# A change to a kernel

A Trainium2 kernel in raw Bass. Each change is traced through the code before it is run; then its result is given, and at the end why.

## The inputs

From the reference program:

~~~python
D_MODEL = 1024
BATCH = 1
SEQ = 1024
DEPTH = 1
CHUNK = 64
Q_BLOCK = 128
SB_HEADS = 8
SB_HEAD_DIM = 64
SB_WIDTH = SB_HEADS * SB_HEAD_DIM
HG_HEADS = 4
HG_HEAD_DIM = 128
HG_WIDTH = HG_HEADS * HG_HEAD_DIM
N_BRANCHES = 2
IN_COLS = 3 * SB_WIDTH + 4 * HG_WIDTH + N_BRANCHES * D_MODEL
N_EXPERTS = 64
TOP_K = 8
N_GROUPS = 8
TOPK_GROUPS = 4
EXPERT_DIM = 256
SHARED_DIM = 256
ROUTED_SCALE = 2.5
DISPATCH_BLOCK = 256
N_MOD = 6
EPS = 1e-6
kernel_name = 'chunk_causal_sb_hgrn2_moe_block'
_drawn_inputs = setup_inputs
def setup_inputs(seed: int = 0) -> dict:
    key = jax.random.key(seed)
    ks = jax.random.split(key, 22)
    f32 = jnp.float32
    L, D = DEPTH, D_MODEL
    def nrm(k, shape, scale):
        return jax.random.normal(k, shape, f32) * scale
    return {
        'x': nrm(ks[0], (BATCH, SEQ, D), 1.0),
        'c': nrm(ks[1], (BATCH, D), 1.0),
        'w_ada': nrm(ks[2], (L, D, N_MOD * D), 0.5 * D ** -0.5),
        'b_ada': nrm(ks[3], (L, N_MOD * D), 0.02),
        'norm1_g': 1.0 + nrm(ks[4], (L, D), 0.02),
        'w_in': nrm(ks[5], (L, D, IN_COLS), D ** -0.5),
        'sb_q_norm_g': 1.0 + nrm(ks[6], (L, SB_HEAD_DIM), 0.02),
        'sb_k_norm_g': 1.0 + nrm(ks[7], (L, SB_HEAD_DIM), 0.02),
        'hg_lb_logits': nrm(ks[8], (DEPTH + 1, HG_WIDTH), 0.1),
        'hg_norm_g': 1.0 + nrm(ks[9], (L, HG_HEAD_DIM), 0.02),
        'w_branch_sb': nrm(ks[10], (L, SB_WIDTH, D), SB_WIDTH ** -0.5),
        'w_branch_hg': nrm(ks[11], (L, HG_WIDTH, D), HG_WIDTH ** -0.5),
        'w_out': nrm(ks[12], (L, D, D), D ** -0.5),
        'norm2_g': 1.0 + nrm(ks[13], (L, D), 0.02),
        'w_router': nrm(ks[14], (L, D, N_EXPERTS), D ** -0.5),
        'router_bias': nrm(ks[15], (L, N_EXPERTS), 0.01),
        'w_e_gate': nrm(ks[16], (L, N_EXPERTS, D, EXPERT_DIM), D ** -0.5),
        'w_e_up': nrm(ks[17], (L, N_EXPERTS, D, EXPERT_DIM), D ** -0.5),
        'w_e_down': nrm(ks[18], (L, N_EXPERTS, EXPERT_DIM, D), EXPERT_DIM ** -0.5),
        'w_s_gate': nrm(ks[19], (L, D, SHARED_DIM), D ** -0.5),
        'w_s_up': nrm(ks[20], (L, D, SHARED_DIM), D ** -0.5),
        'w_s_down': nrm(ks[21], (L, SHARED_DIM, D), SHARED_DIM ** -0.5),
    }
def setup_inputs(seed=0):
    import zlib
    import numpy as np
    out = dict(_drawn_inputs(seed))
    spreads = {}
    factors = {'norm1_g': 4.263,
     'sb_q_norm_g': 23.255,
     'sb_k_norm_g': 25.587,
     'hg_lb_logits': 7.787,
     'hg_norm_g': 6.083,
     'norm2_g': 7.397,
     'router_bias': 5.227}
    for name, (base, spread) in spreads.items():
        noise = np.random.default_rng([zlib.crc32(name.encode()), seed]).standard_normal(out[name].shape)
        drawn = base * np.exp(spread * noise) if base else spread * noise
        out[name] = __import__('jax').numpy.asarray(drawn.astype(out[name].dtype))
    for name, factor in factors.items():
        out[name] = (out[name] * factor).astype(out[name].dtype)
    return out
~~~

## The kernel

This version passes the check below. Parts that the changes do not touch are left out, as marked.

~~~python
from contextlib import ExitStack
import concourse.bass as bass
import concourse.mybir as mybir
F32 = mybir.dt.float32
F32R = mybir.dt.float32r
BF16 = mybir.dt.bfloat16
I32 = mybir.dt.int32
U32 = mybir.dt.uint32
ALU = mybir.AluOpType
ACT = mybir.ActivationFunctionType
AX = mybir.AxisListType.X
P = 128
BANK = 512
EPS = 1e-6
RING = 6
LAG_S, LAG_O = 3, 3
BIG = 3.0e38
def build_program(nc, x, c, w_ada, b_ada, norm1_g, w_in, sb_q_norm_g, sb_k_norm_g, hg_lb_logits,
                  hg_norm_g, w_branch_sb, w_branch_hg, w_out, norm2_g, w_router, router_bias,
                  w_e_gate, w_e_up, w_e_down, w_s_gate, w_s_up, w_s_down, out):
    T, D = x.shape[1], x.shape[2]
    KD = D // P
    TT = T // P
    SBW, HGW = w_branch_sb.shape[1], w_branch_hg.shape[1]
    DH = sb_q_norm_g.shape[1]
    HEADS_HG = HGW // P
    PAIRS = SBW // P
    CH = 64
    NCH = T // CH
    NE, _, FE = w_e_gate.shape[1:]
    TOPK, NG = 8, 8
    GE = NE // NG
    TOPG = 4
    SCALE_R = 2.5
    NTILES = (T * TOPK + NE * (P - 1)) // P
    SLOT_TILES = P
    assert NTILES < SLOT_TILES and D == 1024 and T == 1024
    col = {"sq": 0, "sk": SBW, "v": 2 * SBW, "f": 3 * SBW, "i": 3 * SBW + HGW,
           "q": 3 * SBW + 2 * HGW, "g": 3 * SBW + 3 * HGW, "gs": 3 * SBW + 4 * HGW,
           "gh": 3 * SBW + 4 * HGW + D}
    ctx = ExitStack()
    with ctx:
        def sb(name, shape, dt=F32):
            return ctx.enter_context(nc.sbuf_tensor(name, shape, dt))
        def sem(name):
            return ctx.enter_context(nc.semaphore(name))
        def over(name, off, size, dt=F32R):
            with ExitStack() as freed:
                if off:
                    freed.enter_context(nc.sbuf_tensor(f"{name}_pad", [P, off], F32))
                return freed.enter_context(nc.sbuf_tensor(name, [P, size], dt))
        A_HT, A_O, A_QK, A_VI, A_HG, A_W = 0, 8192, 16384, 24576, 32768, 45056
        gu_parts = [over(f"gate_up_parts{b}", A, 8192) for b, A in enumerate((A_HG, A_O))]
        xg_hi_mem, xg_lo_mem = over("rows_high", A_HT + 2048, 2048), over("rows_low", A_W, 2048)
        gu_raw = [over(f"gate_up{b}", A_QK + 6144 * b, 4096, F32) for b in range(2)]
        arena = sb("arena", [P, 49152])
        def part(off, *shape, of=arena):
            n = 1
            for s in shape:
                n *= s
            flat = of[:, off:off + n]
            if len(shape) == 1:
                return flat
            names = "abcd"[:len(shape)]
            kw = {names[i]: shape[i] for i in range(1, len(shape))}
            return flat.rearrange(f"p ({' '.join(names)}) -> p {' '.join(names)}", **kw)
        hT = part(A_HT, KD, T)
        xt = part(A_O, TT, D)
        ada_w = [part(A_HG + 4096 * q, KD, BANK) if q < 3 else part(A_VI, KD, BANK) for q in range(4)]
        qT, kT = part(A_QK, PAIRS, T), part(A_QK + 4096, PAIRS, T)
        tok_w = {"i": part(A_QK, KD, BANK), "v": part(A_QK + 4096, KD, BANK)}
        tok_out = {"v": part(A_VI, TT, BANK), "i": part(A_VI + 4096, TT, BANK)}
        vtok, itok = tok_out["v"], tok_out["i"]
        chunk_w = [part(A_W + 1024 * r, KD, P) for r in range(4)]
        hgb = [{nm: part(A_HG + 6144 * b + 1024 * i, T) for i, nm in
                enumerate(("qs", "ks", "qg", "kl", "ktok", "sg"))} for b in range(2)]
        o_sb, o_hg = part(A_O, PAIRS, T), part(A_O + 4096, HEADS_HG, T)
        states = part(A_O, NCH, P)
        sc_hg = part(A_O + 2048, BANK)
        o_raw = part(A_O + 2560, T)
        a_e = [part(A_HG + 512 * r, BANK) for r in range(2)]
        a_nlk = [part(A_HG + 1024 + 512 * r, BANK) for r in range(4)]
        a_lb = [part(A_HG + 3072 + 512 * r, BANK) for r in range(4)]
        a_p = [part(A_HG + 5120 + 512 * r, BANK) for r in range(4)]
        a2_sum = [part(A_HG + 7168 + BANK * r, BANK) for r in range(2)]
        mod = part(A_HG + 8192, 4, D)
        gate1b, shift2b, scale2b, gate2b = (mod[:, i, :] for i in range(4))
        a2_w = part(A_W, KD, BANK)
        mg_w = [{"gs": part(A, KD, P), "gh": part(A + 1024, KD, P),
                 "bs": part(A + 2048, 4, P), "bh": part(A + 2560, 4, P)} for A in (A_W, A_HG)]
        mg_t = [[part(A_HG + 6144 + 1024 * r + 512 * i, BANK) for i in range(2)] for r in range(2)]
        mT = part(A_QK, KD, T)
        wo = part(A_VI, KD, D)
        x2 = part(A_HT, TT, D)
        g2b = part(A_W + 3072, D)
        h2row = [part(A_W + 1024 + 1024 * r, D) for r in range(2)]
        out_t = [part(A_W + 3072 + 512 * r, BANK) for r in range(2)]
        h2T = part(A_O, KD, T)
        ws_gu = part(A_HG, KD, 2 * FE)
        ws_d = part(A_HG + 4096, 2, D)
        a_sh = part(A_HG + 6144, 2, T)
        eqb = part(A_VI + 4096, TT, TOPK, NE)
        r_ = [part(A_W + 512 * i, TT, NE) for i in range(8)]
        r_sco, r_cho, r_cm, r_mask, r_gate, r_m8, r_sl, r_x = r_
        r_pm = part(A_VI + 4096, TT + 1, NE)
        e_gu = [part(0, KD, 2 * FE, of=gu_raw[b]) for b in range(2)]
        e_d = [part(A_QK + 6144 * b + 4096, 2, D) for b in range(2)]
        xg = [part(A_HT + 1024 * b, D) for b in range(2)]
        xg_hi = [part(1024 * b, KD, P, of=xg_hi_mem) for b in range(2)]
        xg_lo = [part(1024 * b, KD, P, of=xg_lo_mem) for b in range(2)]
        gu_hi = [part(0, KD, 2 * FE, of=g) for g in gu_parts]
        gu_lo = [part(4096, KD, 2 * FE, of=g) for g in gu_parts]
        e_s = [part(A_HT + 4096 + 256 * b, FE) for b in range(2)]
        e_a = [part(A_HT + 4608 + 256 * b, FE) for b in range(2)]
        e_aT = [part(A_HT + 5120 + 256 * b, 2, P) for b in range(2)]
        e_y = [part(A_HT + 6144 + 1024 * b, D) for b in range(2)]
        shb = part(A_VI + 4096, 2, BANK)
        ident, later, before, ones, blk = (sb(n, [P, P]) for n in ("ident", "later", "before", "ones", "blk"))
        causal = sb("causal", [P, CH])
        scanm = sb("scanm", [P, NCH, CH], BF16)
        tmp = sb("tmp", [P, 2 * T])
        T1, T2 = tmp[:, 0:T], tmp[:, T:2 * T]
        sqx = sb("sqx", [P, BANK])
        sq_t = [part(A_O + 3584, BANK), sqx[:, :]]
# ... lines 125 to 139 left out
        wr = T2[:, BANK:BANK + KD * NE].rearrange("p (k n) -> p k n", k=KD)
        tab = tmp[:, 0:2 * P].rearrange("p (i c) -> p i c", c=2)
        tabi = tmp[:, 256:256 + P].bitcast(I32)
        eid_i = tmp[:, 384:384 + P].bitcast(I32)
        need_i = tmp[:, 512:512 + P].bitcast(I32)
        gat_idx = [tmp[:, 640 + b:641 + b].bitcast(I32) for b in range(2)]
        sca_idx = [tmp[:, 642 + b:643 + b].bitcast(I32) for b in range(2)]
# ... lines 147 to 150 left out
        ps = [ctx.enter_context(nc.psum_tensor(f"ps{b}", [P, BANK], F32)) for b in range(8)]
        h2_d = nc.dram_tensor("h2_rows", (T, D), F32, kind="Internal").ap()
        tab_d = nc.dram_tensor("slot_table", (P * SLOT_TILES, 2), F32, kind="Internal").ap()
# ... lines 154 to 182 left out
        mask_ready, eid_ready = sem("mask_ready"), sem("eid_ready")
        eidtab_ready = sem("eidtab_ready")
        pay_ready, pad_out, scat_out, tab_in = sem("pay_ready"), sem("pad_out"), sem("scat_out"), sem("tab_in")
        tabi_ready = sem("tabi_ready")
        acc_half, acc_out, zero_ready = sem("acc_half"), sem("acc_out"), sem("zero_ready")
        ew_in = [[sem(f"ew_in{b}_{i}") for i in range(3)] for b in range(2)]
        staged = sem("indices_staged")
        pool_turn, sp_turn = sem("pool_turn"), sem("sp_turn")
        xg_zero = sem("xg_zeroed")
        xg_in = [sem(f"xg_in{b}") for b in range(2)]
        xt_ps, xt_hi, xt_lo = sem("xT_in_psum"), sem("xT_high_parts"), sem("xT_low_parts")
        w_hi, w_lo = sem("gate_up_high_parts"), sem("gate_up_low_parts")
        gu_ps, silu_sb, act_sb = sem("gate_up_in_psum"), sem("silu_done"), sem("act_done")
        at_ps, at_sb = sem("aT_in_psum"), sem("aT_in_sbuf")
        y_ps, y_sb = sem("y_in_psum"), sem("y_in_sbuf")
        y_out = [sem(f"y_out{b}") for b in range(2)]
        jobs, where = [], {}
        def job(*j):
            where[j] = len(jobs)
            jobs.append(j)
        job("ada")
        for half in range(2):
            for k in range(KD):
# ... lines 206 to 209 left out
        def proj(kind, cc, half):
            if half == 0:
                chunks.append((kind, cc))
            job("pj", kind, cc, half)
            if kind in ("sq", "sk"):
                pend.append(("qn", kind, cc, half))
                if len(pend) > 1:
                    job(*pend.pop(0))
        spare = [("pt", "v", t) for t in range(TT)] + [(kind, cc, half) for kind in ("sq", "sk")
                                                       for cc in range(PAIRS) for half in range(2)]
        def fill(count):
            for _ in range(count):
                if spare:
                    f = spare.pop(0)
                    if f[0] == "pt":
                        job(*f)
                    else:
                        proj(*f)
# ... lines 228 to 258 left out
        NS = len(steps)
# ... lines 260 to 296 left out
        def emptier(j):
            k = j[0]
            if k == "tr1":
                return "A" if j[1] % 2 else "V"
            if k == "pt":
                return "A" if j[2] % 2 else "V"
            if k == "mg":
                return "A" if j[1] in ("gs", "gh") else "V"
            if k == "o":
                return ""
            return "A" if k in ("pj", "oh", "tr2", "rt", "sg") else "V"
# ... lines 308 to 320 left out
        def bank(n):
            return ps[slot_of[n] % RING]
        def wait_emptied(eng, n):
            if emptier(jobs[n]) == "A":
                eng.wait_ge(act_evac, a_count[n + 1])
            else:
                eng.wait_ge(dve_evac, v_count[n + 1])
        def wait_filled(eng, *j):
            eng.wait_ge(filled, where[j] + 1)
        def bc(ap, shape):
            return ap.to_broadcast(shape)
# ... lines 332 to 335 left out
        def _(sp):
            def small(dst, src):
                sp.dma_start(dst, src).then_inc(small_in, 16)
# ... lines 339 to 372 left out
            def load_merge(dc):
                w = mg_w[dc % 2]
                for kind in ("gs", "gh"):
                    c0 = col[kind] + P * dc
                    sp.dma_start(w[kind], w_in_v[:, :, c0:c0 + P]).then_inc(mg_in[dc % 2], 16)
                for kind, src in (("bs", w_branch_sb), ("bh", w_branch_hg)):
                    sp.dma_start(w[kind], src[0].rearrange("(k p) n -> p k n", p=P)[:, :, P * dc:P * dc + P]
                                 ).then_inc(mg_in[dc % 2], 16)
# ... lines 381 to 404 left out
            sp.dma_start(out[T:T + P, :], zrow).then_inc(acc_out, 16)
            sp.wait_ge(eidtab_ready, 1)
            e_view = {0: w_e_gate[0].rearrange("e (p k) n -> p e k n", k=KD),
                      1: w_e_up[0].rearrange("e (p k) n -> p e k n", k=KD),
                      2: w_e_down[0].rearrange("e (p k) n -> p e k n", k=2)}
            def expert_of(i):
                return (sp.value_load(eid_i[0:1, bass.ds(i, 1)], min_val=0, max_val=NE - 1),
                        sp.value_load(need_i[0:1, bass.ds(i, 1)], min_val=0, max_val=1))
            def load(part_no, dst, e, need, b):
                src = e_view[part_no][:, bass.ds(e, 1), :, :].rearrange("p e k n -> p (e k) n")
                sp.dma_start(dst, src, cond=(need > 0)).then_inc(ew_in[b][part_no], 16)
            def load_gate_up(i, b, split=None):
                e, need = expert_of(i)
                if split is not None:
                    sp.wait_ge(w_lo, split)
                    sp.sem_inc(sp_turn, 1)
                load(0, e_gu[b][:, :, 0:FE], e, need, b)
                load(1, e_gu[b][:, :, FE:2 * FE], e, need, b)
            def load_down(i, b, read=None):
                e, need = expert_of(i)
                if read is not None:
                    sp.wait_ge(y_ps, read)
                    sp.sem_inc(sp_turn, 1)
                load(2, e_d[b], e, need, b)
            for b in range(2):
                load_gate_up(b, b)
                load_down(b, b)
            for t in range(TT):
                sp.wait_ge(acc_half, 2 * t + 2)
                sp.dma_start(out[P * t:P * t + P, :], x2[:, t, :]).then_inc(acc_out, 16)
            for b in range(2):
                load_gate_up(2 + b, b, 4 * (b + 1))
            with sp.Fori(0, NTILES // 2 - 1) as pair:
                i = 2 * pair
                for b in range(2):
                    load_gate_up(i + (b + 4), b, 4 * i + (4 * b + 12))
                    load_down(i + (b + 2), b, 2 * i + (2 * b + 2))
            load_down(NTILES - 1, 0, 2 * NTILES - 4)
            for b in range(2):
                for part_no in range(3):
                    tiles = (NTILES + 1) // 2 - (part_no == 2 and b)
                    sp.wait_ge(ew_in[b][part_no], 16 * tiles)
                sp.wait_ge(y_out[b], 16 * ((NTILES + 1 - b) // 2))
        @block.tensor
        def _(pe):
            def mm(o, l, r, start, stop, skip=False):
                return pe.matmul(o, l, r, start=start, stop=stop, skip_group_check=skip)
            pe.wait_ge(const_ready, 1)
            for n, j in enumerate(jobs):
                kind = j[0]
                if slot_of[n] >= RING:
                    wait_emptied(pe, ring_jobs[slot_of[n] - RING])
                pb = bank(n)
                if kind == "ada":
                    pe.wait_ge(ada_slice, 4 * KD)
                    for m in range(2):
                        for k in range(KD):
                            last = mm(pb[:, KD * m + k:KD * m + k + 1], tmp[:, D * m + k:D * (m + 1):KD],
                                      ones[:, 0:1], True, True)
                elif kind == "tr1":
# ... lines 465 to 608 left out
                elif kind == "cnt":
                    last = mm(pb[:, 0:NE], ones[:, :], r_pm[:, TT, :], True, True)
                elif kind == "eid":
                    pe.wait_ge(eid_ready, 1)
                    last = mm(pb[0:1, 0:P], eidc[:, :], ident[:, :], True, True)
                elif kind == "sd":
                    _, t, half = j
                    wait_emptied(pe, where["su", 1, 1])
                    for f in range(2):
                        last = mm(pb[:, :], a_sh[:, f, P * t:P * t + P], ws_d[:, f, BANK * half:BANK * half + BANK],
                                  f == 0, f == 1)
                last.then_inc(filled, 1)
            def turn_rows(i, b, first=False):
                pe.wait_ge(xg_in[b], (i - b) * 8 + 16)
                if not first:
                    pe.wait_ge(xt_lo, 2 * i)
                for kh in range(2):
                    for q in range(4):
                        last = pe.transpose(ps[kh][:, P * q:P * q + P], xg[b][:, 4 * kh + q:D:KD], ident[:, :])
                    last.then_inc(xt_ps, 1)
            def gate_up(i, b):
                pe.wait_ge(xt_lo, 2 * i + 2)
                pe.wait_ge(w_lo, 4 * i + 4)
                for k in range(KD):
                    o = ps[2 + b][:, :]
                    mm(o, xg_hi[b][:, k, :], gu_hi[b][:, k, :], k == 0, False)
                    mm(o, xg_hi[b][:, k, :], gu_lo[b][:, k, :], False, False)
                    last = mm(o, xg_lo[b][:, k, :], gu_hi[b][:, k, :], False, k == KD - 1)
                last.then_inc(gu_ps, 1)
            def turn_act(i, b):
                pe.wait_ge(act_sb, i + 1)
                for k in range(2):
                    last = pe.transpose(ps[4][:, P * k:P * k + P], e_a[b][:, k:FE:2], ident[:, :])
                last.then_inc(at_ps, 1)
            def down(i, b, y_before):
                pe.wait_ge(at_sb, i + 1)
                pe.wait_ge(ew_in[b][2], (i - b) * 8 + 16)
                for half in range(2):
                    if y_before is not None:
                        pe.wait_ge(y_sb, y_before + (half + 1))
                    for k in range(2):
                        last = mm(ps[5 + half][:, :], e_aT[b][:, k, :], e_d[b][:, k, BANK * half:BANK * half + BANK],
                                  k == 0, k == 1)
                    last.then_inc(y_ps, 1)
            wait_emptied(pe, len(jobs) - 1)
            turn_rows(0, 0, True)
            gate_up(0, 0)
            turn_rows(1, 1)
            gate_up(1, 1)
            turn_act(0, 0)
            turn_rows(2, 0)
            down(0, 0, None)
            gate_up(2, 0)
            turn_act(1, 1)
            turn_rows(3, 1)
            down(1, 1, 0)
            with pe.Fori(1, NTILES // 2) as pair:
                i = 2 * pair
                for b in range(2):
                    gate_up(i + (b + 1), 1 - b)
                    turn_act(i + b, b)
                    turn_rows(i + (b + 2), b)
                    down(i + b, b, 2 * i + (2 * b - 2))
            turn_act(NTILES - 1, 0)
            down(NTILES - 1, 0, 2 * NTILES - 4)
        @block.scalar
        def _(act):
            chain = [0]
            def step(ins):
                chain[0] += 1
                ins.then_inc(act_chain, 1)
                act.wait_ge(act_chain, chain[0])
            tables = [None]
            def A(out_, in_, func, **kw):
                if func in (ACT.Ln, ACT.Exp):
                    if tables[0] != "ln_exp":
                        act.preload_act_table_set("natural_log_exp_and_others")
                    tables[0] = "ln_exp"
                elif func not in (ACT.Square, ACT.Identity, ACT.Abs):
                    tables[0] = func
                return act.activation(out_, in_, func, **kw)
            def rsqrt_guess(r, v, add):
                step(A(r, v, ACT.Ln, bias=add))
                return A(r, r, ACT.Exp, scale=-0.5)
            def row_rsqrt(t):
                rsqrt_guess(rsq[:, t:t + 1], ss[:, t:t + 1], eps_c[:, 0:1]).then_inc(row_guess, 1)
# ... lines 695 to 705 left out
            def hg_step(ins):
                hs[0] += 1
                ins.then_inc(hg_a, 1)
            for n, j in enumerate(jobs):
# ... lines 710 to 720 left out
                elif kind == "pt" and mine:
                    act.copy(tok_out[j[1]][:, j[2], :], pb[:, :]).then_inc(act_evac, 1)
                elif kind == "pj":
                    _, which, cc, half = j
# ... lines 725 to 746 left out
                    else:
# ... lines 748 to 753 left out
                        step(A(sq_t[half], pb[:, :], ACT.Square))
                        act.copy(dst[:, cc, sl], pb[:, :]).then_inc(act_evac, 1)
                elif kind in ("qn", "on"):
                    act.wait_ge(filled, n + 1)
# ... lines 758 to 762 left out
                elif kind == "oh":
# ... lines 764 to 766 left out
                    if h >= 1 and half == 0:
                        act.wait_ge(hg_done, h)
                    act.copy(o_raw[:, sl], pb[:, :]).then_inc(act_evac, 1)
                elif kind == "z":
                    m = j[1]
# ... lines 772 to 790 left out
                elif kind == "o" and j[1] in turn_last:
                    act.wait_ge(filled, n + 1)
                    turn = turn_last.index(j[1])
                    act.copy(o_sb[:, turn // 2, BANK * (turn % 2):BANK * (turn % 2) + BANK],
                             ps[6 + turn % 2][:, :]).then_inc(o_evac, 1)
                elif kind == "mg" and mine:
                    _, which, dc, half = j
# ... lines 798 to 808 left out
                elif kind == "tr2":
                    _, t, kh = j
                    act.copy(h2T[:, 4 * kh:4 * kh + 4, P * t:P * t + P],
                             pb[:, :].rearrange("p (k t) -> p k t", k=4)).then_inc(act_evac, 1)
                elif kind == "rt":
                    A(r_sco[:, j[1], :], pb[:, 0:NE], ACT.Exp, scale=-1.0).then_inc(act_evac, 1)
                elif kind == "sg":
                    _, f, half = j
                    A(a_sh[:, f, BANK * half:BANK * half + BANK], pb[:, :], ACT.Silu).then_inc(act_evac, 1)
            def silu(i, b, reuse):
                act.wait_ge(gu_ps, i + 1)
                if reuse:
                    act.wait_ge(act_sb, i - 1)
                A(e_s[b], ps[2 + b][:, 0:FE], ACT.Silu).then_inc(silu_sb, 1)
            def move_xT(i, b, reuse):
                if reuse:
                    act.wait_ge(gu_ps, i - 1)
                for kh in range(2):
                    act.wait_ge(xt_ps, 2 * i + (kh + 1))
                    act.copy(xg_hi[b][:, 4 * kh:4 * kh + 4, :],
                             ps[kh][:, :].rearrange("p (k t) -> p k t", k=4)).then_inc(xt_hi, 1)
            def weights_hi(i, b, reuse):
                if reuse:
                    act.wait_ge(gu_ps, i - 1)
                for part_no in range(2):
                    act.wait_ge(ew_in[b][part_no], (i - b) * 8 + 16)
                for q in range(4):
                    act.copy(gu_hi[b][:, 2 * q:2 * q + 2, :], e_gu[b][:, 2 * q:2 * q + 2, :]).then_inc(w_hi, 1)
            act.wait_ge(acc_out, 16 * (TT + 1))
            weights_hi(0, 0, False)
            move_xT(0, 0, False)
            weights_hi(1, 1, False)
            silu(0, 0, False)
            move_xT(1, 1, False)
            weights_hi(2, 0, True)
            silu(1, 1, False)
            move_xT(2, 0, True)
            weights_hi(3, 1, True)
            silu(2, 0, True)
            move_xT(3, 1, True)
            with act.Fori(1, NTILES // 2) as pair:
                i = 2 * pair
                for b in range(2):
                    weights_hi(i + (b + 2), b, True)
                    silu(i + (b + 1), 1 - b, True)
                    move_xT(i + (b + 2), b, True)
        @block.vector
        def _(dve):
            chain = [0]
            def step(ins):
                chain[0] += 1
                ins.then_inc(dve_chain, 1)
                dve.wait_ge(dve_chain, chain[0])
            def refine(r, v, add, t):
                step(dve.scalar_tensor_tensor(t, v, add, r, ALU.add, ALU.mult))
                step(dve.tensor_tensor(t, t, r, ALU.mult))
                step(dve.tensor_scalar(t, t, -0.5, 1.5, ALU.mult, ALU.add))
                return dve.tensor_tensor(r, r, t, ALU.mult)
            dve.wait_ge(const_ready, 1)
            dve.wait_ge(small_in, 16 * 10)
            mx, e0, e1, a1 = (lbx[:, i, :] for i in range(4))
            step(dve.tensor_tensor(mx, lbl[:, 0, :], lbl[:, 1, :], ALU.max))
            step(dve.tensor_tensor(e0, lbl[:, 0, :], mx, ALU.subtract))
            dve.tensor_tensor(e1, lbl[:, 1, :], mx, ALU.subtract).then_inc(lb_diff, 1)
            dve.wait_ge(lb_exp, 1)
            step(dve.tensor_tensor(e1, e0, e1, ALU.add))
# ... lines 875 to 877 left out
            step(dve.tensor_tensor(e0, e0, a1, ALU.add))
            step(dve.tensor_scalar(gk[:, :], gk[:, :], float(DH) ** 0.5, None, ALU.mult))
            step(dve.tensor_scalar(gn[:, :], gn[:, :], float(P) ** 0.5, None, ALU.mult))
            half_p, odd_p = pos_i[:, 0:1], pos_i[:, 1:2]
            step(dve.tensor_copy(half_p, piota[:, :]))
# ... lines 883 to 893 left out
            for q in range(4):
                for k in range(KD):
# ... lines 896 to 898 left out
                    if k == 0:
                        dve.tensor_scalar(u, w, cs, None, ALU.mult).then_inc(ada_slice, 1)
                    else:
                        dve.wait_ge(ada_slice, KD * q + k)
# ... lines 903 to 930 left out
            def decay_of(h):
                return decay2[:, h % 2, :]
            def fan(instructions):
                for ins in instructions:
                    chain[0] += 1
                    ins.then_inc(dve_chain, 1)
                dve.wait_ge(dve_chain, chain[0])
            V = dve.tensor_tensor
            four = lambda ap: ap.rearrange("p t (i j) -> p t i j", j=NG)
            def second_norm(t):
                rs, row = rsq[:, TT + t:TT + t + 1], h2row[t % 2]
                dve.wait_ge(row_guess, TT + t + 1)
                step(refine(rs, ss[:, TT + t:TT + t + 1], D * EPS, rst[:, :]))
                if t >= 2:
                    wait_filled(dve, "tr2", t - 2, 1)
                    dve.wait_ge(h2_out[t % 2], 16 * (t // 2))
                step(dve.scalar_tensor_tensor(row, x2[:, t, :], rs, scale2b, ALU.mult, ALU.mult))
                V(row, row, shift2b, ALU.add).then_inc(h2_ready, 1)
# ... lines 949 to 990 left out
            def slots(n, pb):
                ni, nf, tend, base = rsm[:, 5, :].bitcast(I32), rsm[:, 6, :], rsm[:, 7, :], rsm[:, 8, :]
                dve.tensor_scalar(ni, pb[:, 0:NE], float(P - 1), None, ALU.add).then_inc(dve_evac, 1)
                wait_emptied(dve, n)
                step(dve.tensor_scalar(ni, ni, 7, None, ALU.arith_shift_right))
# ... lines 996 to 1023 left out
            def expert_table(n, pb):
                dve.tensor_scalar(eid_i[0:1, :], pb[0:1, 0:P], float(NE - 1), None, ALU.min).then_inc(dve_evac, 1)
                wait_emptied(dve, n)
                step(dve.memset(need_i[0:1, 0:2], 1))
                V(need_i[0:1, 2:P], eid_i[0:1, 2:P], eid_i[0:1, 0:P - 2], ALU.not_equal).then_inc(eidtab_ready, 1)
            for n, j in enumerate(jobs):
                kind = j[0]
# ... lines 1031 to 1103 left out
                elif kind == "z":
# ... lines 1105 to 1117 left out
                    ins.then_inc(nlk_ready, 1)
                    dve.scalar_tensor_tensor(lb, pb[:, c0:BANK], 0.0, e, ALU.min, ALU.subtract).then_inc(dve_evac, 1)
                elif kind == "s":
                    m = j[1]
                    c0 = steps[m][5]
                    lb = a_lb[m % 4][:, c0:BANK]
                    wait_emptied(dve, where["z", m])
                    dve.tensor_tensor(lb, lb, pb[:, c0:BANK], ALU.subtract).then_inc(dve_evac, 1)
                    b, k = m // A2_STEPS, m % A2_STEPS
                    if k < KD:
                        acc, w, cs = a2_sum[b % 2], a2_w[:, k, :], sc_col[:, k:k + 1]
                        if k == 0:
                            dve.wait_ge(silu_c, 1)
                            dve.wait_ge(a2_in, 16 * (b + 1))
                            dve.tensor_scalar(acc, w, cs, None, ALU.mult).then_inc(a2_slice, 1)
                        else:
                            dve.wait_ge(a2_slice, KD * b + k)
# ... lines 1135 to 1183 left out
                    wait_emptied(dve, n)
                    dve.tensor_tensor(xs, xs, t_, ALU.add).then_inc(acc_half, 1)
            dve.wait_ge(tab_in, 16)
            dve.tensor_copy(tabi, tab[:, :, 0]).then_inc(tabi_ready, 1)
            def product(i, b, reuse):
                dve.wait_ge(silu_sb, i + 1)
                if reuse:
                    dve.wait_ge(at_ps, i - 1)
                dve.tensor_tensor(e_a[b], e_s[b], ps[2 + b][:, FE:2 * FE], ALU.mult).then_inc(act_sb, 1)
            def move_aT(i, b, reuse):
                dve.wait_ge(at_ps, i + 1)
                if reuse:
                    dve.wait_ge(y_ps, 2 * i - 2)
                dve.tensor_copy(e_aT[b], ps[4][:, 0:2 * P].rearrange("p (k t) -> p k t", k=2)).then_inc(at_sb, 1)
            def scale_y(i, b, gate, reuse):
                if reuse:
                    dve.wait_ge(y_out[b], (i - b) * 8)
                for half in range(2):
                    dve.wait_ge(y_ps, 2 * i + (half + 1))
                    sl = slice(BANK * half, BANK * half + BANK)
                    dve.scalar_tensor_tensor(e_y[b][:, sl], ps[5 + half][:, :], gate, gate2b[:, sl],
                                             ALU.mult, ALU.mult).then_inc(y_sb, 1)
            def rows_lo(i, b):
                for kh in range(2):
                    dve.wait_ge(xt_hi, 2 * i + (kh + 1))
                    dve.tensor_tensor(xg_lo[b][:, 4 * kh:4 * kh + 4, :],
                                      ps[kh][:, :].rearrange("p (k t) -> p k t", k=4),
                                      xg_hi[b][:, 4 * kh:4 * kh + 4, :].bitcast(F32), ALU.subtract
                                      ).then_inc(xt_lo, 1)
            def weights_lo(i, b):
                for q in range(4):
                    dve.wait_ge(w_hi, 4 * i + (q + 1))
                    ks = slice(2 * q, 2 * q + 2)
                    dve.tensor_tensor(gu_lo[b][:, ks, :], e_gu[b][:, ks, :], gu_hi[b][:, ks, :].bitcast(F32),
                                      ALU.subtract).then_inc(w_lo, 1)
            dve.wait_ge(acc_out, 16 * (TT + 1))
            weights_lo(0, 0)
            rows_lo(0, 0)
            weights_lo(1, 1)
            product(0, 0, False)
            rows_lo(1, 1)
            weights_lo(2, 0)
            move_aT(0, 0, False)
            product(1, 1, False)
            rows_lo(2, 0)
            scale_y(0, 0, tab[:, 0, 1:2], False)
            weights_lo(3, 1)
            move_aT(1, 1, False)
            product(2, 0, True)
            rows_lo(3, 1)
            scale_y(1, 1, tab[:, 1, 1:2], False)
            with dve.Fori(1, NTILES // 2) as pair:
                i = 2 * pair
                for b in range(2):
                    weights_lo(i + (b + 2), b)
                    move_aT(i + b, b, True)
                    product(i + (b + 1), 1 - b, True)
                    rows_lo(i + (b + 2), b)
                    scale_y(i + b, b, tab[:, bass.ds(i + b, 1), 1], True)
            move_aT(NTILES - 1, 0, True)
            scale_y(NTILES - 1, 0, tab[:, NTILES - 1, 1:2], True)
        @block.gpsimd
        def _(pool):
            chain = [0]
            def step(ins):
                chain[0] += 1
                ins.then_inc(pool_chain, 1)
                pool.wait_ge(pool_chain, chain[0])
            def select(ap, pattern, cm, op, fill):
                step(pool.affine_select(out=ap, in_=ap, pattern=pattern, compare_op=op, fill=fill, base=0,
                                        channel_multiplier=cm))
# ... lines 1255 to 1263 left out
            for h in range(2):
                r = slice(CH * h, CH * h + CH)
                step(pool.memset(blk[r, r], 1.0))
                select(causal[r, :], [[1, CH]], -1, ALU.is_ge, 0.0)
# ... lines 1268 to 1326 left out
            for s in range(TT * TOPK):
                if s % TOPK == 0:
                    pool.wait_ge(pay_ready, s // TOPK + 1)
                pool.indirect_dma_start(out=tab_d, out_offset=bass.IndirectOffsetOnAxis(ap=rowi[:, s:s + 1], axis=0),
                                        in_=pay[:, s, :], in_offset=None).then_inc(scat_out, 16)
            pool.wait_ge(scat_out, 16 * TT * TOPK)
            pool.dma_start(tab, tab_d.rearrange("(p i) c -> p i c", p=P)).then_inc(tab_in, 16)
            pool.wait_ge(tabi_ready, 1)
            pool.wait_ge(acc_out, 16 * (TT + 1))
# ... lines 1336 to 1341 left out
            def gather(i, b, col_ap, count):
                pool.tensor_copy(gat_idx[b], col_ap).then_inc(staged, 1)
                pool.wait_ge(staged, count)
                pool.sem_inc(pool_turn, 1)
                pool.indirect_dma_start(out=xg[b], out_offset=None, in_=h2_d,
                                        in_offset=bass.IndirectOffsetOnAxis(ap=gat_idx[b].bitcast(U32), axis=0),
                                        bounds_check=T - 1, oob_is_err=False).then_inc(xg_in[b], 16)
            def scatter(i, b, col_ap, count, reuse):
                if reuse:
                    pool.wait_ge(y_out[b], (i - b) * 8)
                pool.tensor_copy(sca_idx[b], col_ap).then_inc(staged, 1)
                pool.wait_ge(staged, count)
                pool.wait_ge(y_sb, 2 * i + 2)
                if reuse or b:
                    pool.wait_ge(y_out[1 - b], i * 8 + 8 * b)
                pool.sem_inc(pool_turn, 1)
                pool.indirect_dma_start(out=out, out_offset=bass.IndirectOffsetOnAxis(ap=sca_idx[b].bitcast(U32), axis=0),
                                        in_=e_y[b], in_offset=None, compute_op=ALU.add).then_inc(y_out[b], 16)
            for i in range(4):
                if i >= 2:
# ... lines 1362 to 1375 left out
_INS = ["x", "c", "w_ada", "b_ada", "norm1_g", "w_in", "sb_q_norm_g", "sb_k_norm_g", "hg_lb_logits", "hg_norm_g",
        "w_branch_sb", "w_branch_hg", "w_out", "norm2_g", "w_router", "router_bias", "w_e_gate", "w_e_up",
        "w_e_down", "w_s_gate", "w_s_up", "w_s_down"]
def kernel(**inputs):
# ... lines 1380 to 1385 left out
    for name in _INS:
        a = _np.ascontiguousarray(inputs[name])
        arrays[f"in_{name}"] = a
        args.append(nc.dram_tensor(f"in_{name}", a.shape, _mybir.dt.from_np(a.dtype), kind="ExternalInput").ap())
    _, t, d = inputs["x"].shape
    args.append(nc.dram_tensor("out_rows", (t + 128, d), _mybir.dt.float32, kind="ExternalOutput").ap())
# ... lines 1392 to 1395 left out
~~~

## The check

Each version is built for the chip and then run in the instruction-level simulator with its race detector on. The run must end, and the outputs must be finite and agree with the reference within bounds. A version can fail by a data race, a semaphore race, a deadlock, NaN or inf, wrong values, a read of memory that it has not written, or a refusal by the build. The simulator fills memory that was never written with NaN and refuses most reads of bytes that still belong to an earlier tile.

## Change 1, to the kernel above

~~~diff
--- before.py
+++ after.py
@@ -51,8 +51,11 @@
                 return freed.enter_context(nc.sbuf_tensor(name, [P, size], dt))
         A_HT, A_O, A_QK, A_VI, A_HG, A_W = 0, 8192, 16384, 24576, 32768, 45056
         gu_parts = [over(f"gate_up_parts{b}", A, 8192) for b, A in enumerate((A_HG, A_O))]
-        xg_hi_mem, xg_lo_mem = over("rows_high", A_HT + 2048, 2048), over("rows_low", A_W, 2048)
+        xg_hi_mem, xg_lo_mem = over("rows_high", A_HT + 2048, 2048), over("rows_low", A_HG + 8192, 2048)
         gu_raw = [over(f"gate_up{b}", A_QK + 6144 * b, 4096, F32) for b in range(2)]
+        d_parts = [over(f"down_parts{b}", A, 4096) for b, A in enumerate((A_VI + 4096, A_W))]
+        d_raw = [over(f"down{b}", A_QK + 6144 * b + 4096, 2048, F32) for b in range(2)]
+        act_parts = over("act_parts", A_HT + 5120, 1024)
         arena = sb("arena", [P, 49152])
         def part(off, *shape, of=arena):
             n = 1
@@ -104,15 +107,18 @@
         r_sco, r_cho, r_cm, r_mask, r_gate, r_m8, r_sl, r_x = r_
         r_pm = part(A_VI + 4096, TT + 1, NE)
         e_gu = [part(0, KD, 2 * FE, of=gu_raw[b]) for b in range(2)]
-        e_d = [part(A_QK + 6144 * b + 4096, 2, D) for b in range(2)]
+        e_d = [part(0, 2, D, of=d_raw[b]) for b in range(2)]
         xg = [part(A_HT + 1024 * b, D) for b in range(2)]
         xg_hi = [part(1024 * b, KD, P, of=xg_hi_mem) for b in range(2)]
         xg_lo = [part(1024 * b, KD, P, of=xg_lo_mem) for b in range(2)]
         gu_hi = [part(0, KD, 2 * FE, of=g) for g in gu_parts]
         gu_lo = [part(4096, KD, 2 * FE, of=g) for g in gu_parts]
+        d_hi = [part(0, 2, D, of=g) for g in d_parts]
+        d_lo = [part(2048, 2, D, of=g) for g in d_parts]
         e_s = [part(A_HT + 4096 + 256 * b, FE) for b in range(2)]
         e_a = [part(A_HT + 4608 + 256 * b, FE) for b in range(2)]
-        e_aT = [part(A_HT + 5120 + 256 * b, 2, P) for b in range(2)]
+        aT_hi = [part(256 * b, 2, P, of=act_parts) for b in range(2)]
+        aT_lo = [part(512 + 256 * b, 2, P, of=act_parts) for b in range(2)]
         e_y = [part(A_HT + 6144 + 1024 * b, D) for b in range(2)]
         shb = part(A_VI + 4096, 2, BANK)
         ident, later, before, ones, blk = (sb(n, [P, P]) for n in ("ident", "later", "before", "ones", "blk"))
@@ -193,7 +199,8 @@
         xt_ps, xt_hi, xt_lo = sem("xT_in_psum"), sem("xT_high_parts"), sem("xT_low_parts")
         w_hi, w_lo = sem("gate_up_high_parts"), sem("gate_up_low_parts")
         gu_ps, silu_sb, act_sb = sem("gate_up_in_psum"), sem("silu_done"), sem("act_done")
-        at_ps, at_sb = sem("aT_in_psum"), sem("aT_in_sbuf")
+        at_ps, at_hi, at_lo = sem("aT_in_psum"), sem("aT_high_parts"), sem("aT_low_parts")
+        wd_hi, wd_lo = sem("down_high_parts"), sem("down_low_parts")
         y_ps, y_sb = sem("y_in_psum"), sem("y_in_sbuf")
         y_out = [sem(f"y_out{b}") for b in range(2)]
         jobs, where = [], {}
@@ -420,10 +427,10 @@
                     sp.sem_inc(sp_turn, 1)
                 load(0, e_gu[b][:, :, 0:FE], e, need, b)
                 load(1, e_gu[b][:, :, FE:2 * FE], e, need, b)
-            def load_down(i, b, read=None):
+            def load_down(i, b, split=None):
                 e, need = expert_of(i)
-                if read is not None:
-                    sp.wait_ge(y_ps, read)
+                if split is not None:
+                    sp.wait_ge(wd_lo, split)
                     sp.sem_inc(sp_turn, 1)
                 load(2, e_d[b], e, need, b)
             for b in range(2):
@@ -438,8 +445,8 @@
                 i = 2 * pair
                 for b in range(2):
                     load_gate_up(i + (b + 4), b, 4 * i + (4 * b + 12))
-                    load_down(i + (b + 2), b, 2 * i + (2 * b + 2))
-            load_down(NTILES - 1, 0, 2 * NTILES - 4)
+                    load_down(i + (b + 2), b, i + (b + 1))
+            load_down(NTILES - 1, 0, NTILES - 2)
             for b in range(2):
                 for part_no in range(3):
                     tiles = (NTILES + 1) // 2 - (part_no == 2 and b)
@@ -635,27 +642,31 @@
                     mm(o, xg_hi[b][:, k, :], gu_lo[b][:, k, :], False, False)
                     last = mm(o, xg_lo[b][:, k, :], gu_hi[b][:, k, :], False, k == KD - 1)
                 last.then_inc(gu_ps, 1)
-            def turn_act(i, b):
+            def turn_act(i, b, first=False):
                 pe.wait_ge(act_sb, i + 1)
+                if not first:
+                    pe.wait_ge(at_lo, i)
                 for k in range(2):
                     last = pe.transpose(ps[4][:, P * k:P * k + P], e_a[b][:, k:FE:2], ident[:, :])
                 last.then_inc(at_ps, 1)
             def down(i, b, y_before):
-                pe.wait_ge(at_sb, i + 1)
-                pe.wait_ge(ew_in[b][2], (i - b) * 8 + 16)
+                pe.wait_ge(at_lo, i + 1)
+                pe.wait_ge(wd_lo, i + 1)
                 for half in range(2):
                     if y_before is not None:
                         pe.wait_ge(y_sb, y_before + (half + 1))
+                    o, ns = ps[5 + half][:, :], slice(BANK * half, BANK * half + BANK)
                     for k in range(2):
-                        last = mm(ps[5 + half][:, :], e_aT[b][:, k, :], e_d[b][:, k, BANK * half:BANK * half + BANK],
-                                  k == 0, k == 1)
+                        mm(o, aT_hi[b][:, k, :], d_hi[b][:, k, ns], k == 0, False)
+                        mm(o, aT_hi[b][:, k, :], d_lo[b][:, k, ns], False, False)
+                        last = mm(o, aT_lo[b][:, k, :], d_hi[b][:, k, ns], False, k == 1)
                     last.then_inc(y_ps, 1)
             wait_emptied(pe, len(jobs) - 1)
             turn_rows(0, 0, True)
             gate_up(0, 0)
             turn_rows(1, 1)
             gate_up(1, 1)
-            turn_act(0, 0)
+            turn_act(0, 0, True)
             turn_rows(2, 0)
             down(0, 0, None)
             gate_up(2, 0)
@@ -827,31 +838,61 @@
                     act.wait_ge(xt_ps, 2 * i + (kh + 1))
                     act.copy(xg_hi[b][:, 4 * kh:4 * kh + 4, :],
                              ps[kh][:, :].rearrange("p (k t) -> p k t", k=4)).then_inc(xt_hi, 1)
-            def weights_hi(i, b, reuse):
+            def move_aT(i, b, reuse):
                 if reuse:
-                    act.wait_ge(gu_ps, i - 1)
+                    act.wait_ge(y_ps, 2 * i - 2)
+                act.wait_ge(at_ps, i + 1)
+                act.copy(aT_hi[b], ps[4][:, 0:2 * P].rearrange("p (k t) -> p k t", k=2)).then_inc(at_hi, 1)
+            def is_new(i):
+                return act.value_load(need_i[0:1, bass.ds(i, 1)], min_val=0, max_val=1)
+            def split_gate_up(i, b):
                 for part_no in range(2):
                     act.wait_ge(ew_in[b][part_no], (i - b) * 8 + 16)
                 for q in range(4):
                     act.copy(gu_hi[b][:, 2 * q:2 * q + 2, :], e_gu[b][:, 2 * q:2 * q + 2, :]).then_inc(w_hi, 1)
+            def weights_hi(i, b):
+                new = is_new(i)
+                with act.If(new > 0):
+                    act.wait_ge(gu_ps, i - 1)
+                    split_gate_up(i, b)
+                with act.If(new < 1):
+                    act.sem_inc(w_hi, 4)
+            def split_down(i, b):
+                act.wait_ge(ew_in[b][2], (i - b) * 8 + 16)
+                act.copy(d_hi[b], e_d[b]).then_inc(wd_hi, 1)
+            def down_hi(i, b):
+                new = is_new(i)
+                with act.If(new > 0):
+                    act.wait_ge(y_ps, 2 * i - 2)
+                    split_down(i, b)
+                with act.If(new < 1):
+                    act.sem_inc(wd_hi, 1)
+            act.wait_ge(eidtab_ready, 1)
             act.wait_ge(acc_out, 16 * (TT + 1))
-            weights_hi(0, 0, False)
+            split_gate_up(0, 0)
             move_xT(0, 0, False)
-            weights_hi(1, 1, False)
+            split_gate_up(1, 1)
+            split_down(0, 0)
             silu(0, 0, False)
             move_xT(1, 1, False)
-            weights_hi(2, 0, True)
-            silu(1, 1, False)
-            move_xT(2, 0, True)
-            weights_hi(3, 1, True)
-            silu(2, 0, True)
-            move_xT(3, 1, True)
+            for i in range(2):
+                weights_hi(i + 2, i)
+                if i == 0:
+                    split_down(1, 1)
+                else:
+                    down_hi(2, 0)
+                move_aT(i, i, False)
+                silu(i + 1, 1 - i, i == 1)
+                move_xT(i + 2, i, True)
             with act.Fori(1, NTILES // 2) as pair:
                 i = 2 * pair
                 for b in range(2):
-                    weights_hi(i + (b + 2), b, True)
+                    weights_hi(i + (b + 2), b)
+                    down_hi(i + (b + 1), 1 - b)
+                    move_aT(i + b, b, True)
                     silu(i + (b + 1), 1 - b, True)
                     move_xT(i + (b + 2), b, True)
+            move_aT(NTILES - 1, 0, True)
         @block.vector
         def _(dve):
             chain = [0]
@@ -1190,11 +1231,10 @@
                 if reuse:
                     dve.wait_ge(at_ps, i - 1)
                 dve.tensor_tensor(e_a[b], e_s[b], ps[2 + b][:, FE:2 * FE], ALU.mult).then_inc(act_sb, 1)
-            def move_aT(i, b, reuse):
-                dve.wait_ge(at_ps, i + 1)
-                if reuse:
-                    dve.wait_ge(y_ps, 2 * i - 2)
-                dve.tensor_copy(e_aT[b], ps[4][:, 0:2 * P].rearrange("p (k t) -> p k t", k=2)).then_inc(at_sb, 1)
+            def act_lo(i, b):
+                dve.wait_ge(at_hi, i + 1)
+                dve.tensor_tensor(aT_lo[b], ps[4][:, 0:2 * P].rearrange("p (k t) -> p k t", k=2),
+                                  aT_hi[b].bitcast(F32), ALU.subtract).then_inc(at_lo, 1)
             def scale_y(i, b, gate, reuse):
                 if reuse:
                     dve.wait_ge(y_out[b], (i - b) * 8)
@@ -1210,37 +1250,58 @@
                                       ps[kh][:, :].rearrange("p (k t) -> p k t", k=4),
                                       xg_hi[b][:, 4 * kh:4 * kh + 4, :].bitcast(F32), ALU.subtract
                                       ).then_inc(xt_lo, 1)
-            def weights_lo(i, b):
+            def is_new(i):
+                return dve.value_load(need_i[0:1, bass.ds(i, 1)], min_val=0, max_val=1)
+            def split_gate_up(i, b):
                 for q in range(4):
                     dve.wait_ge(w_hi, 4 * i + (q + 1))
                     ks = slice(2 * q, 2 * q + 2)
                     dve.tensor_tensor(gu_lo[b][:, ks, :], e_gu[b][:, ks, :], gu_hi[b][:, ks, :].bitcast(F32),
                                       ALU.subtract).then_inc(w_lo, 1)
+            def weights_lo(i, b):
+                new = is_new(i)
+                with dve.If(new > 0):
+                    split_gate_up(i, b)
+                with dve.If(new < 1):
+                    dve.wait_ge(w_hi, 4 * i + 4)
+                    dve.sem_inc(w_lo, 4)
+            def split_down(i, b):
+                dve.wait_ge(wd_hi, i + 1)
+                dve.tensor_tensor(d_lo[b], e_d[b], d_hi[b].bitcast(F32), ALU.subtract).then_inc(wd_lo, 1)
+            def down_lo(i, b):
+                new = is_new(i)
+                with dve.If(new > 0):
+                    split_down(i, b)
+                with dve.If(new < 1):
+                    dve.wait_ge(wd_hi, i + 1)
+                    dve.sem_inc(wd_lo, 1)
             dve.wait_ge(acc_out, 16 * (TT + 1))
-            weights_lo(0, 0)
+            split_gate_up(0, 0)
             rows_lo(0, 0)
-            weights_lo(1, 1)
+            split_gate_up(1, 1)
+            split_down(0, 0)
             product(0, 0, False)
             rows_lo(1, 1)
-            weights_lo(2, 0)
-            move_aT(0, 0, False)
-            product(1, 1, False)
-            rows_lo(2, 0)
-            scale_y(0, 0, tab[:, 0, 1:2], False)
-            weights_lo(3, 1)
-            move_aT(1, 1, False)
-            product(2, 0, True)
-            rows_lo(3, 1)
-            scale_y(1, 1, tab[:, 1, 1:2], False)
+            for i in range(2):
+                weights_lo(i + 2, i)
+                if i == 0:
+                    split_down(1, 1)
+                else:
+                    down_lo(2, 0)
+                act_lo(i, i)
+                product(i + 1, 1 - i, i == 1)
+                rows_lo(i + 2, i)
+                scale_y(i, i, tab[:, i, 1:2], False)
             with dve.Fori(1, NTILES // 2) as pair:
                 i = 2 * pair
                 for b in range(2):
                     weights_lo(i + (b + 2), b)
-                    move_aT(i + b, b, True)
+                    down_lo(i + (b + 1), 1 - b)
+                    act_lo(i + b, b)
                     product(i + (b + 1), 1 - b, True)
                     rows_lo(i + (b + 2), b)
                     scale_y(i + b, b, tab[:, bass.ds(i + b, 1), 1], True)
-            move_aT(NTILES - 1, 0, True)
+            act_lo(NTILES - 1, 0)
             scale_y(NTILES - 1, 0, tab[:, NTILES - 1, 1:2], True)
         @block.gpsimd
         def _(pool):
~~~

### Trace

1. Hunks in order.
- Memory: `xg_lo_mem` moves from A_W to A_HG + 8192. New: `d_parts` (A_VI + 4096 and A_W, 4096 words each), `d_raw`, `act_parts` (A_HT + 5120, 1024 words).
- Views: `e_d` on `d_raw`; `d_hi`/`d_lo`; `aT_hi`/`aT_lo` replace `e_aT`.
- Semaphores: `at_hi`, `at_lo`, `wd_hi`, `wd_lo`; `at_sb` goes.
- SP: `load_down` waits on `wd_lo` instead of `y_ps`.
- PE: `turn_act` waits on `at_lo`; `down` does six products per half from float32r parts.
- ACT: takes `move_aT`, splits the down weights, and skips splits under `act.If`.
- DVE: `act_lo`, `down_lo`, and matching `dve.If` branches.

2. Word ranges. Gate/up parts are 32768–40960 and 8192–16384. `xg_lo` is 40960–43008. `gu_raw` is 16384–20480 and 22528–26624; `d_raw` is 20480–22528 and 26624–28672. `d_parts` is 28672–32768 and 45056–49152. `xg` is 0–2048, `xg_hi` 2048–4096, `e_s`/`e_a` 4096–5120, `act_parts` 5120–6144, `e_y` 6144–8192. Nothing live overlaps. `gate2b`, which `scale_y` still reads, is the fourth row of `mod`: 44032–45056. Of the rows of `mod`, `xg_lo` covers only `gate1b` and `shift2b`, whose uses belong to the job phase. The arena ends at 49152, so `d_parts[1]` fits exactly.

3. Could the first writes to `d_parts` meet earlier users of A_VI + 4096 and A_W (`r_pm`, `shb`, `r_*`)? ACT waits `eidtab_ready` and `acc_out`, not `tab_in`. However, `split_down(0, 0)` follows `move_xT(0, 0)`, which waits `xt_ps` 1. PE's first `turn_rows` follows `xg_in[0]`, and the gather follows pool's `scat_out` and `tabi_ready`. The scatters and the DVE table work are therefore finished first. `act_parts` overlaps `x2`, whose output DMAs are covered by `acc_out` 16 * (TT + 1).

4. Types and shapes. ACT writes `aT_hi` and `d_hi` into float32r tensors; DVE writes `aT_lo` and `d_lo` the same way. Both operands of every `down` matmul are float32r. Each output is [128, 512] fp32, one bank. `start` is true only for the first product at k = 0 and `stop` only for the last at k = 1, so six products form one group. The three terms match those already used in `gate_up`. `act_lo` has one PSUM input and one SBUF input, which VectorE allows.

5. Bank 4: PE transposes, ACT copies after `at_ps`, DVE subtracts after `at_hi`, and the next `turn_act(i)` waits `act_sb` i + 1 and `at_lo` i. ACT and DVE reads are serial, so no two engines meet there. For `aT_hi[b]`, `move_aT` waits `y_ps` 2i - 2, so `down(i - 2)` has finished with both parts; `aT_lo` follows `at_hi`.

6. Trip counts. NTILES = (8192 + 64 * 127) // 128 = 127. The compute loops run pairs 1 to 62, so i reaches 124. `weights_hi` reaches tile 127, a prefetch that SP also loads (pair 61, i = 122, b = 1 gives 127). `split_down` covers tiles 0 and 1, `down_hi` tile 2, then 3 to 126. `move_aT` covers 0, 1, 2 to 125, then 126. `need_i[127]` lies inside its 128 columns. SP's last `load_down(126)` waits `wd_lo` 125, which is tile 124's split.

7. Deadlock, middle tile i.
- ACT: WH(i+2), DH(i+1), AT(i), S(i+1), XT(i+2).
- DVE: WL(i+2), DL(i+1), AL(i), P(i+1), RL(i+2), Y(i).
- PE: GU(i+1), TA(i), TR(i+2), D(i).

DH(i+1) needs `y_ps` 2i, D(i-1) of the previous round. Its weights come from LD(i+1), which SP issues after LG(i+3) (needs WL(i+1)) and after `wd_lo` i (DL(i-1)); both are earlier. AT(i) needs TA(i), which needs P(i) and AL(i-1), earlier. D(i) needs AL(i) now and DL(i) earlier. No cycle appears.

Start: D(0) needs `wd_lo` 1 and `at_lo` 1. ACT's DH(2) waits `y_ps` 2, from D(0). LD(2) waits `wd_lo` 1 after LG(4) has waited `w_lo` 12, from WL(2). These close. The end calls `move_aT(126)`, `act_lo(126)` and `turn_act(126)` agree.

8. Skipped splits: are the kept parts right? `need_i[i]` is 1 for i < 2 and otherwise `eid[i] != eid[i-2]`. Tile i uses buffer i % 2, last filled for tile i - 2, so a skip leaves the same expert's parts. SP uses the same `need`. When tile i + 2 is new, `gu_ps` i + 1 shows GU(i) done before the rewrite, and `y_ps` does so for the down parts.

9. Who orders the new reads of `need_i`? ACT gains `wait_ge(eidtab_ready, 1)`. DVE wrote it and then waits `acc_out` for all nine DMAs; SP issues the `x2` ones after its own `eidtab_ready` wait. Both are ordered.

10. On a skip nobody waits `ew_in` for tile i, so load i + 2 may start with load i's increments on the same semaphore not waited for. Load i was conditional and writes no bytes. The next ACT wait, for a new tile, asks for the full total including load i, so no partial count satisfies it.

11. Do `act.sem_inc(w_hi, 4)` and `dve.sem_inc(w_lo, 4)` come after pending engine increments on the same counter? WH(i+2) issues four copies; the next inc for tile i + 3 comes after XT(i+2). Waits between them (`at_ps`, `gu_ps` i + 2, `xt_ps`) do not depend on the copies of tile i + 2. The Trainium skill's PSUM page warns that a sequencer-only increment waits for dispatch, not completion, of earlier work. If `sem_inc` is such an instruction, tile i + 3's four counts could satisfy DVE's wait for tile i + 2 early. That would be a semaphore race.

12. Correction of weight. The same page says ScalarE and VectorE queues are strict FIFO. Whether this builder's `sem_inc` goes through that queue or the sequencer alone is not shown by any printed line. Between the copies and the inc stand five more ACT instructions and three rounds of waits on PE work, so an early inc needs ACT well behind its sequencer. `wd_hi` has the same shape, with one copy per tile, and `w_lo`/`wd_lo` on DVE likewise. The skip branch surely runs: clamped tail tiles all carry expert 63. The suspicion stays open, not certain.

13. Weighing. Memory, counts, banks, types and the wait graph all close on printed lines. The riskiest new access is DVE's read of `gu_hi` and `d_hi` behind counters fed both by copies and by bare `sem_inc`. `dve.wait_ge(w_hi, 4 * i + (q + 1))` closes it if increments arrive in ACT program order. The forecast is a pass, with a semaphore race on `w_hi`/`w_lo` as the main alternative.

Verdict before the run: it passes the check (chance of passing: 57 in 100).

### Result

The version failed with a semaphore race.

~~~text
SemaphoreRace: Activation (I-5614) increments semaphore 195:gate_up_high_parts from 8 to 12 and is not ordered after DVE (I-8368)'s wait for it >= 5, which can be met by Activation (I-5580) (incremented it to 5) and also by this update: on hardware the wait may pass after either.
~~~

## Trying a fix

Step 11. ACT's bare `act.sem_inc(w_hi, 4)` for tile 2 (8 to 12) can meet DVE's tile-1 wait for 5 before copy I-5580 completes. Each skip is to wait first on its own counter; `wd_hi`, `w_lo` and `wd_lo` get the same.

~~~diff
--- before.py
+++ after.py
@@ -857,4 +857,5 @@
                     split_gate_up(i, b)
                 with act.If(new < 1):
+                    act.wait_ge(w_hi, 4 * i)
                     act.sem_inc(w_hi, 4)
             def split_down(i, b):
@@ -867,4 +868,5 @@
                     split_down(i, b)
                 with act.If(new < 1):
+                    act.wait_ge(wd_hi, i)
                     act.sem_inc(wd_hi, 1)
             act.wait_ge(eidtab_ready, 1)
@@ -1265,4 +1267,5 @@
                 with dve.If(new < 1):
                     dve.wait_ge(w_hi, 4 * i + 4)
+                    dve.wait_ge(w_lo, 4 * i)
                     dve.sem_inc(w_lo, 4)
             def split_down(i, b):
@@ -1275,4 +1278,5 @@
                 with dve.If(new < 1):
                     dve.wait_ge(wd_hi, i + 1)
+                    dve.wait_ge(wd_lo, i)
                     dve.sem_inc(wd_lo, 1)
             dve.wait_ge(acc_out, 16 * (TT + 1))
~~~

Before tile i, `w_hi` and `w_lo` total 4 * i and the down counters total i, so each new wait needs only earlier increments of its own engine and adds no cycle. Each bare increment then follows every increment that an earlier wait counted. The main remaining risk is a second fault behind the first, most likely on `ew_in`, where a skipped tile no longer waits for its conditional load. The counts there close, so a pass is expected. Chance of passing: 80 in 100.

The patched version passed the check.

The run confirms that with the four waits the version passes. The patched version was not run on a chip. The patch cures the fault and keeps the whole change. On a skip ACT or DVE now stops until its own earlier splits are complete. No run tested the `wd_hi`, `w_lo` and `wd_lo` waits alone, so the need for each is argued from the code, not proven.

## Why change 1 failed

An increment that a wait did not count but that could meet it is safe only if ordered after that wait or after the increments it counted. By the Trainium skill's PSUM page, semaphore operations run on the sequencer, which waits for dispatch, not completion, so on a chip DVE could subtract an unfinished `gu_hi` (not run). Before the change only copies raised `w_hi`, in ScalarE's FIFO order.

The trace in hindsight. Step 11 set down the right pattern, but step 12 discounted it: "Whether this builder's `sem_inc` goes through that queue or the sequencer alone is not shown by any printed line". The PSUM page lists "sem ops" among sequencer-only instructions, so the FIFO it cites for engine work gives `sem_inc` no place behind the copies. The five later ACT instructions and the waits were then treated as distance, although step 11 had just found that those waits do not depend on the copies.

Steps 11 and 12 looked only at the steady loop. Tracing the start, tile 1 copied and tile 2 skipped, gives the pair directly: four ACT copies or activations stand between, and no wait that needs `w_lo` past 4. Step 13 then closed the riskiest access conditionally, on "if increments arrive in ACT program order", and forecast a pass.

To carry over. When a skipped branch replaces instruction-attached increments by a bare `sem_inc` on the same counter, check that the bare increment is ordered after each earlier wait that it could meet, or after the increments which that wait counted. A wait by its engine for the counter's earlier total gives the second; intervening waits help if they depend on that earlier wait or on those increments, not by mere distance.
